# A change to a kernel

A Trainium2 kernel in Tile. Each change is traced through the code before it is run; then its result is given, and at the end why.

## The inputs

From the reference program:

~~~python
D_MODEL = 1024
BATCH = 1
SEQ = 1024
DEPTH = 1
CHUNK = 64
D_MIX = D_MODEL
EPS = 1e-6
GM_WIDTH = D_MIX // 4
GM_HEADS = 4
GM_HEAD_DIM = GM_WIDTH // GM_HEADS
GM_BLOCK = 128
CV_WIDTH = D_MIX // 4
CV_KERNEL = 31
DN_WIDTH = D_MIX // 2
DN_HEAD_DIM = 128
DN_HEADS = DN_WIDTH // DN_HEAD_DIM
DN_CONV = 4
D_FF = -(-8 * D_MODEL // (3 * 256)) * 256
SPLIT_SIZES = (GM_WIDTH, GM_WIDTH, CV_WIDTH, CV_WIDTH,
               DN_WIDTH, DN_WIDTH, DN_WIDTH, DN_WIDTH, DN_HEADS, DN_HEADS)
D_PROJ = 2 * GM_WIDTH + 2 * CV_WIDTH + 4 * DN_WIDTH + 2 * DN_HEADS
kernel_name = "hybrid_gmlp_conv_deltanet_block"
_first_inputs = setup_inputs
_narrow_inputs = setup_inputs
~~~

The reference program's inputs, by name, type and shape:

~~~text
x: float32 [1, 1024, 1024]
mix_norm_g: float32 [1, 1024]
w_in: float32 [1, 1024, 3080]
gm_ln_g: float32 [1, 256]
gm_ln_b: float32 [1, 256]
gm_ws: float32 [1, 4, 128, 128]
gm_bs: float32 [1, 4, 128]
cv_dw_w: float32 [1, 31, 256]
cv_dw_b: float32 [1, 256]
cv_ln_g: float32 [1, 256]
cv_ln_b: float32 [1, 256]
dn_conv_w: float32 [1, 4, 1536]
dn_a_log: float32 [1, 4]
dn_dt_bias: float32 [1, 4]
dn_norm_g: float32 [1, 128]
w_out: float32 [1, 1024, 1024]
ffn_norm_g: float32 [1, 1024]
w_gate: float32 [1, 1024, 2816]
w_up: float32 [1, 1024, 2816]
w_down: float32 [1, 2816, 1024]
final_norm_g: float32 [1024]
~~~

## The kernel

This version passes the check below. Parts that the changes do not touch are left out, as marked.

~~~python
from contextlib import ExitStack
import concourse.bass as bass
import concourse.tile as tile
from concourse import mybir
from concourse.masks import make_identity, make_upper_triangular
from concourse._compat import with_exitstack
F32 = mybir.dt.float32
F32R = mybir.dt.float32r
BF16 = mybir.dt.bfloat16
AF = mybir.ActivationFunctionType
ALU = mybir.AluOpType
PSUM = bass.MemoryType.PSUM
DRAM = bass.MemoryType.DRAM
P = 128
T = 1024
D = 1024
H = 512
KT = 8
NC = 8
NH = 4
WARM = 8
EPS = 1e-6
NEG = -1e30
FT = 22
GROUP = 8
LAST = 16
V_MIXG, V_FFNG, V_FING = 0, 8, 16
V_DWB, V_LNG, V_LNB, V_NG, V_BS = 24, 26, 28, 30, 31
V_CONV, V_DW = 35, 83
V_ALL = 145
@with_exitstack
def tile_kernel(ctx: ExitStack, tc: tile.TileContext, xT, wt, wub, wv, wout, wg, wu, wd, wdl,
                vecs, rows, wsT, out):
    nc = tc.nc
    PE, ACT, DVE, POOL = nc.tensor, nc.scalar, nc.vector, nc.gpsimd
    const = ctx.enter_context(tc.tile_pool(name="const", bufs=1))
    wp = ctx.enter_context(tc.tile_pool(name="wp", bufs=3))
    kqp = ctx.enter_context(tc.tile_pool(name="kqp", bufs=4))
    c4p = ctx.enter_context(tc.tile_pool(name="c4p", bufs=4))
    dp = ctx.enter_context(tc.tile_pool(name="dp", bufs=50))
    cvp = ctx.enter_context(tc.tile_pool(name="cvp", bufs=3))
    fp = ctx.enter_context(tc.tile_pool(name="fp", bufs=3))
    sp = ctx.enter_context(tc.tile_pool(name="sp", bufs=2))
    dram = ctx.enter_context(tc.tile_pool(name="dram", bufs=1, space=DRAM))
    pmm = ctx.enter_context(tc.tile_pool(name="pmm", bufs=4, space=PSUM))
    paux = ctx.enter_context(tc.tile_pool(name="paux", bufs=3, space=PSUM))
    pmisc = ctx.enter_context(tc.tile_pool(name="pmisc", bufs=1, space=PSUM))
    def dt(name, dtype=F32):
        return dp.tile([P, H], dtype, tag="d", name=name)
    def d3(name, dtype=F32):
        return dp.tile([P, NH, P], dtype, tag="d", name=name)
    def ft(name):
        return fp.tile([P, H], F32, tag="f", name=name)
    def c4(name, shape):
        return c4p.tile(shape, F32, tag="c4", name=name)
    def mm_ps(name):
        return pmm.tile([P, H], F32, tag="mm", name=name)
    def aux3(name):
        return paux.tile([P, NH, P], F32, tag="aux", name=name)
    def aux(name):
        return paux.tile([P, H], F32, tag="aux", name=name)
    def misc3(name):
        return pmisc.tile([P, NH, P], F32, tag="misc", name=name)
    def misc(name):
        return pmisc.tile([P, H], F32, tag="misc", name=name)
    def f32(ap):
        return ap.bitcast(F32)
    def split(src, name):
        hi, lo = dt(f"{name}_h", F32R), dt(f"{name}_l", F32R)
        ACT.copy(hi, src)
        DVE.tensor_tensor(lo, src, f32(hi), op=ALU.subtract)
        return hi, lo
    vec = const.tile([P, V_ALL], F32, name="vec")
# ... lines 74 to 76 left out
    ident = const.tile([P, P], F32, name="ident")
    packs = [dt(f"pack{i}") for i in range(2)]
    npack = 0
    def small(n=1):
        nonlocal npack
        if npack % 16 + n > 16:
            npack += 16 - npack % 16
        t, o = packs[npack // 16], (npack % 16) * 32
        npack += n
        v = t[:, o:o + 32 * n]
        return v.rearrange("p (c h) -> p c h", h=32 * n // NC)
    make_identity(nc, ident)
    make_upper_triangular(nc, tri, val=1.0, diag=True)
    ones = const.tile([P, P], F32, name="ones")
    DVE.memset(ones, 1.0)
    ps = misc("clock")
    for i in range(WARM):
        PE.matmul(ps[:, 0:P], lhsT=ones, rhs=ones, start=True, stop=True)
    epsc = const.tile([P, 1], F32, name="epsc")
    DVE.memset(epsc, EPS)
    ACT.copy(const.tile([P, 1], F32, name="first"), epsc)
    xh, xl = [[None, None] for _ in range(KT)], [[None, None] for _ in range(KT)]
    WH = 528
    def split_w(raw, name):
        n = raw.shape[1]
        hi, lo = (wp.tile([P, WH], F32R, tag=g, name=f"{name}_{g[0]}", bufs=6)[:, 0:n] for g in ("hi", "lo"))
        ACT.copy(hi, raw)
        DVE.tensor_tensor(lo, raw, f32(hi), op=ALU.subtract)
        return hi, lo
    def load_raw(src, name, n=1024):
        raw = wp.tile([P, 1024], F32, tag="raw", name=f"{name}_r", bufs=2)
        nc.sync.dma_start(raw[:, 0:n], src)
        return raw
    def load_w(src, name):
        raw = load_raw(src, name)
        return [split_w(raw[:, i * H:(i + 1) * H], f"{name}{i}") for i in range(2)]
    def cols(w, part, c):
        return w[c // H][part][:, c % H:c % H + P]
    PASSES = ((0, 0), (0, 1), (1, 0))
    NS = 3
    w0 = [[[wp.tile([P, WH], F32R, tag=g, name=f"w0{h}{i}_{g[0]}", bufs=6)[:, 0:H] for g in ("hi", "lo")]
           for i in range(2)] for h in range(NS)]
    w0t = [kqp.tile([P, 2, 1024], F32, tag="kq", name=f"w0r{i}") for i in range(2)]
    w0r = [w0t[h // 2][:, h % 2] for h in range(NS)]
    ps0 = [[(mm_ps if h < 2 else aux)(f"pk{h}{hf}") for hf in range(2)] for h in range(NS)]
    for kt in range(KT):
        raw = c4(f"xraw{kt}", [P, T])
# ... lines 124 to 137 left out
        for hf in range(2):
# ... lines 139 to 144 left out
        sqk = cvp.tile([P, T], F32, tag="cv", name=f"sqx{kt}")
# ... lines 146 to 150 left out
    def k_outer(kt):
        for h in range(NS):
            for a, b in PASSES:
                for hf in range(2):
                    PE.matmul(ps0[h][hf], lhsT=cols(w0[h], a, kt * P), rhs=(xh, xl)[b][kt][hf],
                              start=(kt == 0 and a + b == 0), stop=(kt == KT - 1 and a == 1))
# ... lines 157 to 159 left out
    rowc = const.tile([P, 8], F32, name="rowc")
    r = const.tile([P, NC], F32, name="r")
    rbc = [dt(f"rbc{i}") for i in range(2)]
    def token_sums(parts, w, name):
        ps = misc(f"ss{name}")
        for j, t in enumerate(parts):
            for i in range(w // P):
                PE.matmul(ps[:, i:i + 1], lhsT=t[:, i * P:(i + 1) * P], rhs=ones[:, 0:1], start=(i + j == 0),
                          stop=(j == len(parts) - 1), skip_group_check=True)
        return ps
    rt = const.tile([P, NC], F32, name="rt")
    ACT.activation(rt, token_sums([sqx], T, "x")[:, 0:NC], AF.Sqrt, bias=epsc, scale=1.0 / D)
    DVE.reciprocal(r, rt)
    for hf in range(2):
        ps = (misc3, aux3)[hf](f"rb{hf}")
# ... lines 175 to 182 left out
    def proj(wtile, name):
        ps = [mm_ps(f"{name}_{hf}") for hf in range(2)]
        for kt in range(KT):
            for a, b in PASSES:
                for hf in range(2):
                    proj.last = PE.matmul(ps[hf], lhsT=cols(wtile, a, kt * P), rhs=(xh, xl)[b][kt][hf],
                                          start=(kt == 0 and a + b == 0), stop=(kt == KT - 1 and a == 1))
        return ps
    def conv4_in(ps, name):
        pre = c4(f"pre{name}", [P, T + 4])
        POOL.memset(pre[:, 0:4], 0.0)
        for hf in range(2):
            DVE.tensor_tensor(pre[:, 4 + hf * H:4 + (hf + 1) * H], ps[hf], rbc[hf], op=ALU.mult)
        return pre
    def conv4(pre, ct, name):
        acc = c4(f"acc{name}", [P, T])
        w = lambda m: vec[:, V_CONV + 4 * ct + m:V_CONV + 4 * ct + m + 1]
        DVE.tensor_scalar(acc, pre[:, 1:1 + T], w(0), None, op0=ALU.mult)
        for m in range(1, 4):
            DVE.scalar_tensor_tensor(acc, pre[:, 1 + m:1 + m + T], w(m), acc, op0=ALU.mult, op1=ALU.add)
        return acc
    def cv_in(j, pg, pa):
        y = cvp.tile([P, T + 30], F32, tag="cv", name=f"cy{j}")
        POOL.memset(y[:, 0:30], 0.0)
        for hf in range(2):
            hs = slice(hf * H, (hf + 1) * H)
            g = ft(f"cg{j}{hf}")
            DVE.tensor_tensor(g, pg[hf], rbc[hf], op=ALU.mult)
            ACT.activation(g, g, AF.Sigmoid)
            DVE.tensor_tensor(g, g, rbc[hf], op=ALU.mult)
            DVE.tensor_tensor(y[:, 30 + hf * H:30 + (hf + 1) * H], pa[hf], g, op=ALU.mult)
        return y
    kh = [kqp.tile([P, NH, H], F32, tag="kq", name=f"k{i}") for i in range(2)]
    qh = [kqp.tile([P, NH, H], F32, tag="kq", name=f"q{i}") for i in range(2)]
    sums = [small(), small()]
    KTd = dram.tile([NC, P, NH, P], F32, name="KTd")
    def qk_head(pre, h, which):
        dst = (qh, kh)[which]
        acc = conv4(pre, 4 * which + h, f"{which}{h}")
        for hf in range(2):
# ... lines 223 to 226 left out
            for i in range(NH):
                junk = sp.tile([P, P], BF16, name="junk")
# ... lines 229 to 237 left out
    Md = dram.tile([P, NC * NH, P], F32, name="Md")
# ... lines 239 to 244 left out
    UGd = dram.tile([2, P, NH, 256], F32, name="UGd")
    wparts = [split_w(load_raw(wub[i], f"wub{i}", WH)[:, 0:WH], f"wub{i}") for i in range(4)]
    for c in range(NC):
        hf, i = divmod(c, NH)
        ps = mm_ps(f"pu{c}")
# ... lines 250 to 266 left out
    DVE.tensor_scalar(s1, e, 2.0, None, op0=ALU.add)
    DVE.reciprocal(s1, s1)
    DVE.tensor_tensor(s1, s1, e, op=ALU.mult)
    s2 = small()
    DVE.tensor_tensor(s2, s1, s1, op=ALU.mult)
# ... lines 272 to 275 left out
    DVE.scalar_tensor_tensor(pl, pl, 1.0, s1, op0=ALU.add, op1=ALU.mult)
    DVE.tensor_scalar(z, z, 0.0, None, op0=ALU.max)
    DVE.scalar_tensor_tensor(pl, pl, 2.0, z, op0=ALU.mult, op1=ALU.add)
    ea = const.tile([P, NH], F32, name="ea")
# ... lines 280 to 284 left out
    DVE.tensor_scalar(beta, beta, 1.0, None, op0=ALU.add)
    DVE.reciprocal(beta, beta)
    ssk = small()
    DVE.tensor_scalar(ssk, sums[1], EPS, None, op0=ALU.add)
    bk = small()
    DVE.reciprocal(bk, ssk)
    DVE.tensor_tensor(bk, bk, beta, op=ALU.mult)
# ... lines 292 to 296 left out
    gps = paux.tile([P, 2, NC, NH], F32, tag="aux", name="gps")
# ... lines 298 to 311 left out
    Gd = dram.tile([NC * NH, P], F32, name="Gd")
    grow = paux.tile([NC * NH, P], F32, tag="aux", name="grow")
# ... lines 314 to 318 left out
    LTd = dram.tile([P, NC * NH, P], F32, name="LTd")
    QKd = dram.tile([NC, P, NH, P], F32, name="QKd")
    VSd = dram.tile([NC, P, NH, P], F32, name="VSd")
    def blocks_of(t, b):
        bs = slice(32 * b, 32 * b + 32)
        return t[bs, :, bs].rearrange("j u i -> u j i")
    DTs = []
    for c in range(NC):
        DT = d3(f"DT{c}")
        nc.sync.dma_start(DT, Gd[c * NH:(c + 1) * NH].rearrange("(o h) i -> o h i", o=1).to_broadcast([P, NH, P]))
        POOL.affine_select(out=DT, in_=DT, compare_op=ALU.is_ge, fill=NEG, base=0,
                           pattern=[[0, NH], [1, P]], channel_multiplier=-1)
# ... lines 331 to 335 left out
    for c in range(NC):
        hf, i = divmod(c, NH)
        cs = slice(i * P, (i + 1) * P)
        us = slice(c * NH, (c + 1) * NH)
        DT = DTs[c]
# ... lines 341 to 348 left out
        POOL.tensor_tensor(lt, lt, DT, op=ALU.mult)
        nc.sync.dma_start(LTd[:, us], lt)
    blk = c4("blk", [P, 32, 32])
# ... lines 352 to 370 left out
        hf, i = divmod(c, NH)
# ... lines 372 to 375 left out
        DVE.tensor_tensor(DTs[c], pq, DTs[c], op=ALU.mult)
        nc.sync.dma_start(QKd[c], DTs[c])
    for h in range(NH):
        ps = proj(load_w(wt[12 + h], f"wv_{h}"), f"pv_{h}")
        acc = conv4(conv4_in(ps, f"v{h}"), 8 + h, f"v{h}")
        ACT.activation(acc, acc, AF.Silu)
        for hf in range(2):
            pt = aux3(f"vt{h}{hf}")
            for i in range(NH):
                c = hf * NH + i
                PE.transpose(pt[:, i], acc[:, c * P:(c + 1) * P], ident)
            t = d3(f"vs{h}{hf}")
            DVE.tensor_tensor(t, pt, sk[:, hf * NH:(hf + 1) * NH, h:h + 1].to_broadcast([P, NH, P]), op=ALU.mult)
            nc.sync.dma_start(VSd[hf * NH:(hf + 1) * NH, :, h].rearrange("c p v -> p c v"), t)
    def prep(c):
        hf, i = divmod(c, NH)
# ... lines 392 to 405 left out
        W = sp.tile([P, NH, 64], F32, tag="W", name="W")[:, :, 0:32]
        for k in up:
            ACT.copy(W[k], pw[k, :, 0:32])
        pm = aux3(f"pm{c}")
        for h in range(NH):
# ... lines 411 to 421 left out
        W2 = sp.tile([P, NH, 64], F32, tag="W", name="W2")
        ACT.copy(W2[64:128], pw[64:128, :, 0:64])
        pm = aux3(f"pm2{c}")
        for h in range(NH):
# ... lines 426 to 430 left out
    def yc_out(hf):
        yc[hf] = kqp.tile([P, NH, H], F32, tag="kq", name=f"yc{hf}")
        for h in range(NH):
            ps = aux3(f"yc{h}{hf}")
            for i2 in range(NH):
                PE.transpose(ps[:, i2], qh[hf][:, h, i2 * P:(i2 + 1) * P], ident)
            ACT.activation(yc[hf][:, h], ps.rearrange("p a b -> p (a b)"), AF.Copy, scale=vec[:, V_NG:V_NG + 1])
    so = small()
    rr = small()
    S = None
    ready = prep(0)
    for c in range(NC):
        hf, i = divmod(c, NH)
# ... lines 444 to 460 left out
        if c < NC - 1:
# ... lines 462 to 464 left out
            S = d3(f"Sn{c}")
            if c == 0:
                DVE.tensor_copy(S, pS)
            else:
                for h in range(NH):
                    DVE.scalar_tensor_tensor(S[:, h], So[:, h], egl[:, c, h:h + 1], pS[:, h],
# ... lines 471 to 481 left out
        if c > 0:
            DVE.tensor_tensor(o, po, o, op=ALU.add)
        else:
            ACT.copy(o, po)
        for h in range(NH):
            junk = sp.tile([P, P], BF16, name="junk")
# ... lines 488 to 496 left out
        if c == NH:
            yc_out(0)
            sg1 = kqp.tile([P, NH, H], F32, tag="kq", name="sg1")
    pg = proj(load_w(wt[3], "wcg1"), "pcg1")
    ycv.append(cv_in(1, pg, proj(load_w(wt[1], "wca1"), "pca1")))
    yab = dram.tile([2, 2, P, H], F32, name="yab")
    def rstd_of(dst, mvt, name):
        t = const.tile([P, NC], F32, name=f"sd{name}")
        ACT.activation(t, mvt[:, :, 1], AF.Sqrt, bias=epsc)
        DVE.reciprocal(dst, t)
    wsm = fp.tile([P, NH, P], F32, tag="f", name="wsm")
    nc.sync.dma_start(wsm, wsT)
    for h in range(NH):
        POOL.affine_select(out=wsm[:, h], in_=wsm[:, h], compare_op=ALU.is_ge, fill=0.0, base=0,
                           pattern=[[1, P]], channel_multiplier=-1)
    wparts = [w for i in range(2) for w in load_w(wv[i], f"wv{i}")]
    ug = [c4(f"ugr{i}", [P, NH, 256]) for i in range(2)]
    for hf in range(2):
        nc.sync.dma_start(ug[hf], UGd[hf])
    vg = [c4(f"vg{i}", [P, NH, 256]) for i in range(2)]
    mv = const.tile([P, NC, 2], F32, name="mv")
    for c in range(NC):
        hf, i = divmod(c, NH)
        ps = mm_ps(f"pv{c}")
        for kt in range(KT):
            hi, lo = wparts[kt // 2]
            o = (kt % 2) * 256
            for a, b in ((xh, hi), (xl, hi), (xh, lo)):
                PE.matmul(ps[:, 0:256], lhsT=a[kt][hf][:, i * P:(i + 1) * P], rhs=b[:, o:o + 256],
                          start=(kt == 0 and a is xh and b is hi), stop=(kt == KT - 1 and b is lo))
        ACT.activation(vg[hf][:, i], ps[:, 0:256], AF.Gelu, scale=r[:, c:c + 1])
        st = sp.tile([P, 6], F32, name="st")
        DVE.bn_stats(st, vg[hf][:, i])
        DVE.bn_aggr(mv[:, c], st)
    def gating():
        gr = const.tile([P, NC], F32, name="gr")
        rstd_of(gr, mv, "g")
        for c in range(NC):
            hf, i = divmod(c, NH)
            DVE.tensor_scalar(vg[hf][:, i], vg[hf][:, i], mv[:, c, 0:1], gr[:, c:c + 1],
                              op0=ALU.subtract, op1=ALU.mult)
        for hf in range(2):
            POOL.tensor_tensor(vg[hf], vg[hf], rowb[:, None, 0:256].to_broadcast([P, NH, 256]), op=ALU.mult)
# ... lines 540 to 549 left out
        for kt in range(2):
            for hf in range(2):
# ... lines 552 to 554 left out
                y = ft(f"yat{kt}{hf}")
                ACT.copy(y, ps.rearrange("p a b -> p (a b)"))
                nc.sync.dma_start(yab[kt, hf], y)
    for h in range(NH):
        ps = proj(load_w(wt[16 + h], f"wg_{h}"), f"pg_{h}")
        for hf in range(2):
            t = sg1[:, h] if hf else ft(f"sg{h}")
            DVE.tensor_tensor(t, ps[hf], rbc[hf], op=ALU.mult)
            ACT.activation(t, t, AF.Silu)
# ... lines 564 to 569 left out
    mvc = const.tile([P, NC, 2], F32, name="mvc")
    cr = const.tile([P, NC], F32, name="cr")
    sdc = const.tile([P, NC], F32, name="sdc")
    ca = [cvp.tile([P, T], F32, tag="cv", name=f"ca{j}") for j in range(2)]
    for j in range(2):
        for hf in range(2):
# ... lines 576 to 581 left out
    def conv_out(hf):
        cc = slice(hf * NH, (hf + 1) * NH)
        ytk = c4(f"ytk{hf}", [P, NH, 256])
        for i2 in range(2):
            ps = misc3(f"cvt{hf}{i2}")
            for i in range(2):
                c = hf * NH + 2 * i2 + i
                for j in range(2):
                    PE.transpose(ps[:, 2 * i + j], ca[j][:, c * P:(c + 1) * P], ident)
            ACT.copy(ytk[:, 2 * i2:2 * i2 + 2], ps.rearrange("p (a b) c -> p a (b c)", a=2))
            for i in range(2 * i2, 2 * i2 + 2):
                st = sp.tile([P, 6], F32, name="st")
# ... lines 594 to 597 left out
        for i in range(NH):
            c = hf * NH + i
            DVE.tensor_scalar(ytk[:, i], ytk[:, i], mvc[:, c, 0:1], cr[:, c:c + 1], op0=ALU.subtract, op1=ALU.mult)
        ys = []
        for j in range(2):
# ... lines 603 to 612 left out
    X1d = dram.tile([KT, 2, P, H], F32, name="X1d")
    HB = KT // 2
    def block(tiles):
        return [t[:, i] for t in tiles for i in range(t.shape[1])]
    def split_b(blk, k, src):
        ACT.copy(blk[0][k], src)
        DVE.tensor_tensor(blk[1][k], src, f32(blk[0][k]), op=ALU.subtract)
    def mix_in(hf):
        for kt in range(2):
            t = c4(f"ya{kt}{hf}", [P, H])
            nc.sync.dma_start(t, yab[kt, hf])
            mix[hf][kt] = split(t, f"mya{kt}{hf}")
        for h in range(NH):
            if hf == 1:
                POOL.tensor_tensor(yc[1][:, h], yc[1][:, h], sg1[:, h], op=ALU.mult)
            mix[hf][4 + h] = split(yc[hf][:, h], f"myc{h}{hf}")
    def mix_conv(hf):
        for kt, y in enumerate(conv_out(hf)):
            mix[hf][2 + kt] = split(y, f"myb{kt}{hf}")
    def out_mm(ps, n, hf, wtile, kts):
        for kt in kts:
            for a, b in PASSES:
                out_mm.last = PE.matmul(ps, lhsT=cols(wtile, a, kt * P), rhs=mix[hf][kt][b],
                                        start=(kt == 0 and a + b == 0), stop=(kt == 3 and a == 1))
    def token_scale(ps, w, name):
        n = w // P
        t = sp.tile([P, NH], F32, tag="ts", name=f"ts{name}")[:, 0:n]
        ACT.activation(t, ps[:, 0:n], AF.Sqrt, bias=epsc, scale=1.0 / D)
        DVE.reciprocal(t, t)
        rb = misc(f"rw{name}")
        for i in range(n):
            PE.matmul(rb[:, i * P:(i + 1) * P], lhsT=t[:, i:i + 1].to_broadcast([P, P]), rhs=ident,
                      start=(i == 0), stop=True, skip_group_check=True)
        return rb
    def warm(t):
        j = sp.tile([P, 1], F32, tag="warm", name="warm")
        ACT.activation(j, t[:, 0:1], AF.Sqrt)
    def scale(hf, n):
        t = x1[hf][n]
        DVE.scalar_tensor_tensor(t, t, vec[:, V_FFNG + n:V_FFNG + n + 1], rh[hf], op0=ALU.mult, op1=ALU.mult)
    def block_h2(n0, src):
        bt = [block([kqp.tile([P, HB, H], F32R, tag="kq", name=f"b{n0}{i}")]) for i in range(2)]
        for k in range(HB):
            scale(0, n0 + k)
            split_b(bt, k, src[n0 + k])
        return bt
    b0, b1 = x1
    sq, rh = {}, {}
    mix_in(0)
    mix_conv(0)
    for hf in range(2):
        acc = ft(f"sqa{hf}")
        n = 0
        for grp in ((3, 1, 1, 1, 1, 1) if hf == 0 else (1,) * KT):
            ns = range(n, n + grp)
            pss = [mm_ps(f"po{hf}{m}") for m in ns]
# ... lines 669 to 671 left out
            for ps, m, wtile in zip(pss, ns, wts):
                out_mm(ps, m, hf, wtile, (2, 3))
            if hf == 1 and n == 1:
                with tc.issue_after(out_mm.last.ins):
                    rh[0] = token_scale(token_sums(sq[0], H, "x0"), H, "x0")
                B11, B21 = (block_h2(n0, b0) for n0 in (0, HB))
            for ps, m in zip(pss, ns):
                dst = x1[hf][m] = dt(f"x1{hf}{m}")
                xr = ft(f"xr{hf}{m}")
                nc.sync.dma_start(xr, xT[m, :, hf * H:(hf + 1) * H])
                DVE.tensor_tensor(dst, ps, xr, op=ALU.add)
                nc.sync.dma_start(X1d[m, hf], dst)
                if m == 0:
                    ACT.activation(acc, dst, AF.Square)
                    warm(acc)
                else:
                    ACT.activation(xr, dst, AF.Square)
                    if m < KT - 1 or hf == 0:
                        POOL.tensor_tensor(acc, acc, xr, op=ALU.add)
            n += grp
            if n == 3 and hf == 0:
                mix_in(1)
            if n == 6 and hf == 0:
                mix_conv(1)
        sq[hf] = (acc, xr) if hf else (acc,)
    def product(ps, w, blk, first, last):
        for k in range(HB):
            for a, b in PASSES:
                PE.matmul(ps, lhsT=w[a][:, k * P:(k + 1) * P], rhs=blk[b][k], start=(first and k == 0 and a + b == 0),
                          stop=(last and k == HB - 1 and a == 1), skip_group_check=True)
    class Matrix:
        def __init__(self, src, f, name, blk):
            self.src, self.f, self.name, self.blk, self.row = src, f, name, blk, {}
        def load(self, i):
            self.row[i] = load_raw(self.src[self.f + i], f"{self.name}{i}")
        def part(self, i, j):
            return self.row[i][:, j * H:(j + 1) * H]
        def weights12(self):
            n = self.name
            self.w1, self.w2 = split_w(self.part(0, 0), f"w1{n}"), split_w(self.part(0, 1), f"w2{n}")
        def begin(self, mid=None):
            n = self.name
            self.X, Y = mm_ps(f"X{n}"), aux(f"Y{n}")
            product(self.X, self.w1, self.blk["B11"], True, False)
            if mid:
                mid()
            self.c11 = dt(f"c11{n}")
            ACT.copy(self.c11, self.X)
            product(Y, self.w2, self.blk["B21"], True, True)
            DVE.tensor_tensor(self.c11, Y, self.c11, op=ALU.add)
        def sums(self):
            n = self.name
            a11, a12, a21, a22 = (self.part(i, j) for i in range(2) for j in range(2))
            self.s1, self.s2, self.s3 = (dt(f"s{i}{n}") for i in range(1, 4))
            POOL.tensor_tensor(self.s1, a21, a22, op=ALU.add)
            POOL.tensor_tensor(self.s2, self.s1, a11, op=ALU.subtract)
            POOL.tensor_tensor(self.s3, a11, a21, op=ALU.subtract)
        def weights65(self):
            self.w6, self.w5 = split_w(self.s2, f"w6{self.name}"), split_w(self.s1, f"w5{self.name}")
        def weights74(self):
            self.w7, self.w4 = split_w(self.s3, f"w7{self.name}"), split_w(self.part(1, 1), f"w4{self.name}")
        def weights3(self, eng=None):
            (eng or POOL).tensor_tensor(self.s2, self.part(0, 1), self.s2, op=ALU.subtract)
            self.w3 = split_w(self.s2, f"w3{self.name}")
        def weights(self):
            self.sums()
            self.weights65()
            self.weights74()
            self.weights3()
        def product5(self):
            self.Z = aux(f"Z{self.name}")
            product(self.Z, self.w5, self.blk["T1"], True, False)
        def product6(self):
            product(self.X, self.w6, self.blk["T2"], False, False)
            self.c12 = dt(f"c12{self.name}")
            ACT.copy(self.c12, self.X)
        def product7(self):
            product(self.X, self.w7, self.blk["T3"], False, False)
            self.c22 = dt(f"c22{self.name}")
            ACT.copy(self.c22, self.X)
            DVE.tensor_tensor(self.c22, self.Z, self.c22, op=ALU.add)
        def end(self):
            product(self.X, self.w4, self.blk["T4"], False, True)
            product(self.Z, self.w3, self.blk["B22"], False, True)
            DVE.tensor_tensor(self.c12, self.Z, self.c12, op=ALU.add)
        def product3(self):
            self.W = misc(f"W{self.name}")
            product(self.W, self.w3, self.blk["B22"], True, True)
        def end4(self):
            product(self.X, self.w4, self.blk["T4"], False, True)
            for ps in (self.Z, self.W):
                DVE.tensor_tensor(self.c12, ps, self.c12, op=ALU.add)
    ffn = {"B11": B11, "B21": B21}
    seq = [Matrix(src, 2 * p, f"{n}{p}", ffn) for p in range(FT // 2) for src, n in ((wg, "g"), (wu, "u"))]
    def first(m, mid=None):
        m.load(0)
        if isinstance(m, Down):
            m.load(1)
        m.weights12()
        m.begin(mid)
    def rest(m, both=False):
        for i in range(0 if both else 2 if isinstance(m, Down) else 1, 2):
            m.load(i)
        m.weights()
    def sums1():
        sq[1] = token_sums(sq[1], H, "x1")
    T1, T2, T4 = (ffn.setdefault(t, [[None] * HB for i in range(2)]) for t in ("T1", "T2", "T4"))
    def split_d(blk, k, src, name):
        blk[0][k], blk[1][k] = split(src, f"{name}{k}")
    def tiles_b22(name):
        return [block([c4p.tile([P, 2, H], F32R, tag="c4", name=f"B22{name}{i}{j}") for j in range(2)])
                for i in range(2)]
    def tiles_t3(name):
        return [block([cvp.tile([P, 2, H], F32R, tag="cv", name=f"T3h{name}{i}") for i in range(2)]),
                block([cvp.tile([P, 2, H], F32R, tag="cv", name=f"T3l{name}")])
                + [dt(f"T3l{name}{k}", F32R) for k in range(2)]]
    for m in (seq[1], seq[2], seq[3]):
        m.load(0)
        m.weights12()
    m = seq[0]
    seq[1].begin(sums1)
    rh[1] = token_scale(sq[1], H, "x1")
    for i in range(2):
        m.load(i)
    m.sums()
    m.weights12()
    for k in range(HB):
        scale(1, k)
        (POOL if k % 2 else DVE).tensor_tensor(b0[k], b1[k], b0[k], op=ALU.subtract)
        split_d(T1, k, b0[k], "T1")
    m.weights65()
    seq[2].begin()
    for k in range(HB):
        scale(1, HB + k)
        DVE.tensor_tensor(b0[k], b1[HB + k], b0[k], op=ALU.subtract)
        split_d(T2, k, b0[k], "T2")
    seq[3].begin()
    B22 = ffn["B22"] = tiles_b22("")
    for k in range(HB):
        split_b(B22, k, b1[HB + k])
    m.weights3()
    m.weights74()
    m.begin()
    T3 = ffn["T3"] = tiles_t3("")
    for k in range(HB):
        POOL.tensor_tensor(b1[k], b1[HB + k], b1[k], op=ALU.subtract)
        split_b(T3, k, b1[k])
    m.product5()
    m.product6()
    m.product3()
    for k in range(HB):
        POOL.tensor_tensor(b0[HB + k], b0[HB + k], b0[k], op=ALU.subtract)
        split_d(T4, k, b0[HB + k], "T4")
    ff = {}
    FFd = dram.tile([FT, 2, P, H], F32, name="FFd")
    def gate_out(g):
        for t in (g.c11, g.c22, g.c12):
            ACT.activation(t, t, AF.Silu)
        g.c21 = dt(f"c21{g.name}")
        ACT.activation(g.c21, g.X, AF.Silu)
    def up_out(g, u):
        f = g.f
        DVE.tensor_tensor(g.c21, u.X, g.c21, op=ALU.mult)
        for a, b in ((g.c11, u.c11), (g.c22, u.c22), (g.c12, u.c12)):
            DVE.tensor_tensor(a, a, b, op=ALU.mult)
        for i, hf, t in ((0, 0, g.c11), (1, 1, g.c22), (1, 0, g.c21), (0, 1, g.c12)):
            nc.sync.dma_start(FFd[f + i, hf], t)
    class Down(Matrix):
        def load(self, j):
            self.row[j] = load_raw(self.src[j, self.f // 2], f"{self.name}{j}")
        def part(self, i, j):
            return self.row[j][:, i * H:(i + 1) * H]
        def acc(self, i, hf):
            t = dt(f"xa{self.name}{i}{hf}")
            nc.sync.dma_start(t, X1d[self.f + i, hf])
            return t
        def put(self, i, hf, t):
            nc.sync.dma_start(X1d[self.f + i, hf], t)
        def begin(self, mid=None):
            n = self.name
            self.X, Y = mm_ps(f"X{n}"), aux(f"Y{n}")
            self.x11, self.x12 = self.acc(0, 0), self.acc(0, 1)
            product(self.X, self.w1, self.blk["B11"], True, False)
            c = dt(f"c11{n}")
            ACT.copy(c, self.X)
            product(Y, self.w2, self.blk["B21"], True, True)
            DVE.tensor_tensor(self.x11, Y, self.x11, op=ALU.add)
            POOL.tensor_tensor(self.x11, self.x11, c, op=ALU.add)
            self.put(0, 0, self.x11)
        def product6(self):
            product(self.X, self.w6, self.blk["T2"], False, False)
            DVE.tensor_tensor(self.x12, self.X, self.x12, op=ALU.add)
        def product7(self):
            product(self.X, self.w7, self.blk["T3"], False, False)
            self.x22, self.x21 = self.acc(1, 1), self.acc(1, 0)
            c = dt(f"c22{self.name}")
            ACT.copy(c, self.X)
            DVE.tensor_tensor(self.x22, self.Z, self.x22, op=ALU.add)
            POOL.tensor_tensor(self.x22, self.x22, c, op=ALU.add)
            self.put(1, 1, self.x22)
        def end(self):
            product(self.X, self.w4, self.blk["T4"], False, True)
            DVE.tensor_tensor(self.x21, self.X, self.x21, op=ALU.add)
            self.put(1, 0, self.x21)
            product(self.Z, self.w3, self.blk["B22"], False, True)
            DVE.tensor_tensor(self.x12, self.Z, self.x12, op=ALU.add)
            self.put(0, 1, self.x12)
    class Group:
        def __init__(self, gi):
            self.gi, self.blk, self.raw = gi, {}, [[None] * GROUP for hf in range(2)]
        def load(self, k):
            for hf in range(2):
                t = self.raw[hf][k] = dt(f"fr{self.gi}{k}{hf}")
                nc.sync.dma_start(t, FFd[GROUP * self.gi + k, hf])
        def first_rows(self, n):
            src = self.raw[0][n * HB:(n + 1) * HB]
            bt = self.blk[("B11", "B21")[n]] = [
                block([kqp.tile([P, HB, H], F32R, tag="kq", name=f"fb{self.gi}{n}{i}")]) for i in range(2)]
            for k in range(HB):
                split_b(bt, k, src[k])
        def t1(self):
            b0, b1 = self.raw
            T = self.blk["T1"] = [[None] * HB for i in range(2)]
            for k in range(HB):
                (POOL if k % 2 else DVE).tensor_tensor(b0[k], b1[k], b0[k], op=ALU.subtract)
                split_d(T, k, b0[k], f"fT1{self.gi}")
        def t2(self):
            b0, b1 = self.raw
            T = self.blk["T2"] = [[None] * HB for i in range(2)]
            for k in range(HB):
                (POOL if k % 2 else DVE).tensor_tensor(b0[k], b1[HB + k], b0[k], op=ALU.subtract)
                split_d(T, k, b0[k], f"fT2{self.gi}")
        def t3(self):
            b0, b1 = self.raw
            T = self.blk["T3"] = tiles_t3(f"f{self.gi}")
            B = self.blk["B22"] = tiles_b22(f"f{self.gi}")
            for k in range(HB):
                POOL.tensor_tensor(b1[k], b1[HB + k], b1[k], op=ALU.subtract)
                split_b(T, k, b1[k])
            for k in range(HB):
                split_b(B, k, b1[HB + k])
        def t4(self):
            b0, b1 = self.raw
            T = self.blk["T4"] = [[None] * HB for i in range(2)]
            for k in range(HB):
                POOL.tensor_tensor(b0[HB + k], b0[HB + k], b0[k], op=ALU.subtract)
                split_d(T, k, b0[HB + k], f"fT4{self.gi}")
    groups = [Group(gi) for gi in range(LAST // GROUP)]
    opener = {}
    for gr in groups:
        opener[len(seq)] = gr
        seq += [Down(wd[2 * gr.gi:2 * gr.gi + 2], n, f"d{gr.gi}{n}", gr.blk) for n in range(0, KT, 2)]
    raws = {}
    def load_late(f, hf):
        raws[f, hf] = dt(f"fr{f}{hf}")
        nc.sync.dma_start(raws[f, hf], FFd[f, hf])
    def split_late(f, hf):
        ff[f, hf] = split(raws[f, hf], f"ff{f}{hf}")
    def down(ps, terms, hf, first=True, last=True, cs=slice(0, H)):
        for i, (wtile, c, f) in enumerate(terms):
            for a, b in PASSES:
                PE.matmul(ps[:, 0:cs.stop - cs.start], lhsT=cols(wtile, a, c), rhs=ff[f, hf][b][:, cs],
                          start=(first and i + a + b == 0), stop=(last and i == len(terms) - 1 and a == 1),
                          skip_group_check=True)
    def group_terms(n, wtile):
        return [(wtile, (n % 2) * H + k * P, LAST + k) for k in range(4)]
    xf = {}
    def last_tiles():
        for hf in range(2):
            for i in range(2):
                t = kqp.tile([P, HB, H], F32, tag="kq", name=f"xf{hf}{i}")
                for k in range(HB):
                    xf[HB * i + k, hf] = t[:, k]
        for n in range(KT):
            for hf in range(2):
                nc.sync.dma_start(xf[n, hf], X1d[n, hf])
    def open_late(n):
        ps = mm_ps(f"pdl{n}0")
        down(ps, group_terms(n, wlate[n & 6]), 0, last=False)
        return ps
    for i, m in enumerate(seq):
        nxt = seq[i + 1] if i + 1 < len(seq) else None
        new = opener.get(i + 1)
        if nxt is None:
            for k in range(6):
                load_late(LAST + k, 0)
        elif i + 4 in opener or i + 3 in opener:
            gr = opener.get(i + 4) or opener.get(i + 3)
            for k in range(HB):
                gr.load(k + (0 if i + 4 in opener else HB))
        if i > 0:
            m.product6()
            if new:
                new.first_rows(0)
            m.product5()
            if new:
                new.first_rows(1)
        m.product7()
        if new:
            new.t1()
        if nxt is None:
            for k in range(4):
                split_late(LAST + k, 0)
            wlate = {n: load_w(wd[LAST // 4, n // 2], f"wd{n}") for n in (0, 2)}
            opened = [open_late(0)]
        elif i >= 3:
            first(nxt)
        if new:
            new.t2()
        if nxt is not None:
            rest(nxt, i < 3)
        if 0 < i < 3:
            m.product3()
        if i < 3:
            m.end4()
        else:
            m.end()
        if new:
            new.t3()
            new.t4()
        if i < FT:
            if i % 2 == 0:
                gate_out(m)
                g = m
            else:
                up_out(g, m)
    last_tiles()
    for k in range(6):
        load_late(LAST + k, 1)
    for k in (4, 5):
        split_late(LAST + k, 0)
    for k in range(6):
        split_late(LAST + k, 1)
    opened += [open_late(n) for n in (1, 2, 3)]
    def load_d(src, name):
        raw = load_raw(src, name)
        return [split(raw[:, j * H:(j + 1) * H], f"{name}{j}") for j in range(2)]
    wl = load_d(wdl[0], "wdl0")
    wlate[4] = load_w(wd[LAST // 4, 2], "wd4")
    wl = wl + load_d(wdl[1], "wdl1")
    wlate[6] = load_d(wd[LAST // 4, 3], "wd6")
    def finish(c0, c1, sums):
        hf, w = c0 // H, c1 - c0
        cs = slice(c0 - hf * H, c1 - hf * H)
        rb = token_scale(token_sums(sums, w, f"f{c0}"), w, f"f{c0}")
        if c0 != H:
            rs = ft(f"rs{c0}")
            ACT.copy(rs[:, 0:w], rb[:, 0:w])
        yield
        for n in range(0, KT, 2):
            t = dp.tile([P, 2, w], F32, tag="d", name=f"out{n}{c0}") if w == 256 else None
            for i in range(2):
                o, x, g = t[:, i] if w == 256 else dt(f"out{n + i}{c0}"), xf[n + i, hf][:, cs], vec[:, V_FING + n + i:V_FING + n + i + 1]
                if n + i in (0, 2, 4) and c0 != H:
                    ACT.activation(x, x, AF.Copy, scale=g)
                    POOL.tensor_tensor(o, x, rs[:, 0:w], op=ALU.mult)
                else:
                    DVE.scalar_tensor_tensor(o, x, g, rb[:, 0:w], op0=ALU.mult, op1=ALU.mult)
                if w != 256:
# ... lines 1031 to 1035 left out
    for c0, c1 in ((0, H), (H, H + H // 2), (H + H // 2, T)):
        hf, w = c0 // H, c1 - c0
        cs = slice(c0 - hf * H, c1 - hf * H)
        acc = dt(f"sqf{c0}")
        apart = KT - 2 if c1 == T else KT
        parts = [acc]
        for j, n in enumerate(range(KT)):
            terms = [(wl, n * 2 * P + k * P, LAST + 4 + k) for k in range(2)]
            if n < 4 and c0 == 0:
                ps = opened[n]
                down(ps, terms, hf, first=False)
            else:
                ps = mm_ps(f"pdl{n}{c0}")
                down(ps, group_terms(n, wlate[n & 6]) + terms, hf, cs=cs)
            dst = xf[n, hf][:, cs]
            added = DVE.tensor_tensor(dst, ps[:, 0:w], dst, op=ALU.add).ins
            if j == 0:
                ACT.activation(acc[:, 0:w], dst, AF.Square)
                if c0 == 0:
                    warm(acc)
            else:
                t = dt(f"sqt{n}{c0}")
                ACT.activation(t[:, 0:w], dst, AF.Square)
                if j < apart:
                    POOL.tensor_tensor(acc[:, 0:w], acc[:, 0:w], t[:, 0:w], op=ALU.add)
                else:
                    parts.append(t)
            if j >= 1:
                next(pend, None)
        with tc.issue_after(added):
            for _ in pend:
                pass
        pend = finish(c0, c1, parts)
    for _ in pend:
        pass
def _layout(np, i):
    def c(a):
        return np.ascontiguousarray(a)
    def tiles(w):
        k, n = w.shape
        return c(w.reshape(k // P, P, n // P, P).transpose(2, 1, 0, 3)).reshape(n // P, P, k)
    def col(a):
        return c(a.reshape(-1, P).T)
    x = i["x"][0]
    w = i["w_in"][0]
    ub = np.concatenate([w[:, 0:256], w[:, 3072:3080]], axis=1).reshape(KT, P, 264).transpose(1, 0, 2)
    wub = c(ub.reshape(P, 4, 2 * 264).transpose(1, 0, 2))
    wv = c(w[:, 256:512].reshape(2, 4, P, 256).transpose(0, 2, 1, 3)).reshape(2, P, 1024)
    d = i["w_down"][0]
    d5 = d[0:20 * P].reshape(5, 4, P, 4, 2, P)
    wd = c(d5.transpose(0, 3, 2, 4, 1, 5)).reshape(5, 4, P, 1024)
    dl = d[20 * P:].reshape(2, P, 2, 4, P)
    wdl = c(dl.transpose(2, 1, 3, 0, 4)).reshape(2, P, 1024)
# ... lines 1089 to 1094 left out
    return {
        "xT": c(x.T).reshape(KT, P, T),
        "wt": tiles(w[:, 512:3072]), "wub": wub, "wv": wv, "wout": tiles(i["w_out"][0]),
        "wg": tiles(i["w_gate"][0]), "wu": tiles(i["w_up"][0]), "wd": wd, "wdl": wdl,
        "vecs": c(vecs), "rows": c(rows), "wsT": c(i["gm_ws"][0].transpose(2, 0, 1)),
    }
def kernel(**inputs):
# ... lines 1102 to 1105 left out
    from concourse.bass_utils import run_bass_kernel_spmd as _run
    nc = _bacc.Bacc("TRN2", target_bir_lowering=False, num_devices=1)
    arrays, args = {}, []
    for name, a in _layout(_np, {k: _np.asarray(v) for k, v in inputs.items()}).items():
        arrays[f"in_{name}_dram"] = a
        args.append(nc.dram_tensor(f"in_{name}_dram", a.shape, _mybir.dt.from_np(a.dtype), kind="ExternalInput").ap())
    args.append(nc.dram_tensor("out_0_dram", (D, T), F32, kind="ExternalOutput").ap())
# ... lines 1113 to 1117 left out
~~~

## The check

Each version is built for the chip and then run in the instruction-level simulator with its race detector on. The run must end, and the outputs must be finite and agree with the reference within bounds. A version can fail by a data race, a semaphore race, a deadlock, NaN or inf, wrong values, a read of memory that it has not written, or a refusal by the build. The simulator fills memory that was never written with NaN and refuses most reads of bytes that still belong to an earlier tile. Tile gives a tile its slot at its first write; tiles of one tag take their slots in the order in which the code first writes them, while other ready work may be reordered; a deadlock over slots is found when the kernel is built.

## Change 1, to the kernel above

~~~diff
--- before.py
+++ after.py
@@ -703,7 +703,7 @@
         def __init__(self, src, f, name, blk):
             self.src, self.f, self.name, self.blk, self.row = src, f, name, blk, {}
         def load(self, i):
-            self.row[i] = load_raw(self.src[self.f + i], f"{self.name}{i}")
+            self.row[i] = load_raw(self.src[self.f[i]], f"{self.name}{i}")
         def part(self, i, j):
             return self.row[i][:, j * H:(j + 1) * H]
         def weights12(self):
@@ -762,7 +762,10 @@
             for ps in (self.Z, self.W):
                 DVE.tensor_tensor(self.c12, ps, self.c12, op=ALU.add)
     ffn = {"B11": B11, "B21": B21}
-    seq = [Matrix(src, 2 * p, f"{n}{p}", ffn) for p in range(FT // 2) for src, n in ((wg, "g"), (wu, "u"))]
+    pairs = [(GROUP * (p // HB) + p % HB + HB * i) if p < LAST // 2 else 2 * p + i
+             for p in range(FT // 2) for i in range(2)]
+    seq = [Matrix(src, pairs[2 * p:2 * p + 2], f"{n}{p}", ffn)
+           for p in range(FT // 2) for src, n in ((wg, "g"), (wu, "u"))]
     def first(m, mid=None):
         m.load(0)
         if isinstance(m, Down):
@@ -770,7 +773,7 @@
         m.weights12()
         m.begin(mid)
     def rest(m, both=False):
-        for i in range(0 if both else 2 if isinstance(m, Down) else 1, 2):
+        for i in range(0 if both else 1 + isinstance(m, Down), 2):
             m.load(i)
         m.weights()
     def sums1():
@@ -823,108 +826,98 @@
         POOL.tensor_tensor(b0[HB + k], b0[HB + k], b0[k], op=ALU.subtract)
         split_d(T4, k, b0[HB + k], "T4")
     ff = {}
-    FFd = dram.tile([FT, 2, P, H], F32, name="FFd")
+    PARTS = ("B11", "B21", "T2", "T1", "T3", "T4", "B22")
+    FFd = dram.tile([LAST // 2, len(PARTS), P, H], F32, name="FFd")
+    FLd = dram.tile([FT - LAST, 2, P, H], F32, name="FLd")
     def gate_out(g):
         for t in (g.c11, g.c22, g.c12):
             ACT.activation(t, t, AF.Silu)
         g.c21 = dt(f"c21{g.name}")
         ACT.activation(g.c21, g.X, AF.Silu)
-    def up_out(g, u):
-        f = g.f
+    def up_out(g, u, p):
         DVE.tensor_tensor(g.c21, u.X, g.c21, op=ALU.mult)
-        for a, b in ((g.c11, u.c11), (g.c22, u.c22), (g.c12, u.c12)):
+        for a, b in ((g.c11, u.c11), (g.c12, u.c12), (g.c22, u.c22)):
             DVE.tensor_tensor(a, a, b, op=ALU.mult)
-        for i, hf, t in ((0, 0, g.c11), (1, 1, g.c22), (1, 0, g.c21), (0, 1, g.c12)):
-            nc.sync.dma_start(FFd[f + i, hf], t)
+        if p >= LAST // 2:
+            for i, hf, t in ((0, 0, g.c11), (0, 1, g.c12), (1, 1, g.c22), (1, 0, g.c21)):
+                nc.sync.dma_start(FLd[g.f[i] - LAST, hf], t)
+            return
+        t1, t2, t4 = (dt(f"T{i}{p}") for i in (1, 2, 4))
+        DVE.tensor_tensor(t1, g.c12, g.c11, op=ALU.subtract)
+        DVE.tensor_tensor(t2, g.c22, t1, op=ALU.subtract)
+        DVE.tensor_tensor(g.c12, g.c22, g.c12, op=ALU.subtract)
+        DVE.tensor_tensor(t4, g.c21, t2, op=ALU.subtract)
+        for i, t in enumerate((g.c11, g.c21, t2, t1, g.c12, t4, g.c22)):
+            nc.sync.dma_start(FFd[p, i], t)
     class Down(Matrix):
         def load(self, j):
-            self.row[j] = load_raw(self.src[j, self.f // 2], f"{self.name}{j}")
+            self.row[j] = load_raw(self.src[j, self.f[0] // 2], f"{self.name}{j}")
         def part(self, i, j):
             return self.row[j][:, i * H:(i + 1) * H]
         def acc(self, i, hf):
-            t = dt(f"xa{self.name}{i}{hf}")
-            nc.sync.dma_start(t, X1d[self.f + i, hf])
-            return t
-        def put(self, i, hf, t):
-            nc.sync.dma_start(X1d[self.f + i, hf], t)
+            t = self.x[i, hf] = dt(f"xa{self.name}{i}{hf}")
+            nc.sync.dma_start(t, X1d[self.f[i], hf])
+        def put(self, i, hf):
+            if self is not seq[-1]:
+                nc.sync.dma_start(X1d[self.f[i], hf], self.x[i, hf])
+        def add(self, i, hf, ps, last=False):
+            x = self.x[i, hf]
+            DVE.tensor_tensor(x, ps, x, op=ALU.add)
+            if last:
+                self.put(i, hf)
         def begin(self, mid=None):
-            n = self.name
+            n, self.x = self.name, {}
             self.X, Y = mm_ps(f"X{n}"), aux(f"Y{n}")
-            self.x11, self.x12 = self.acc(0, 0), self.acc(0, 1)
+            self.acc(0, 0)
             product(self.X, self.w1, self.blk["B11"], True, False)
-            c = dt(f"c11{n}")
-            ACT.copy(c, self.X)
+            self.add(0, 0, self.X)
             product(Y, self.w2, self.blk["B21"], True, True)
-            DVE.tensor_tensor(self.x11, Y, self.x11, op=ALU.add)
-            POOL.tensor_tensor(self.x11, self.x11, c, op=ALU.add)
-            self.put(0, 0, self.x11)
+            self.add(0, 0, Y, True)
         def product6(self):
+            self.acc(0, 1)
             product(self.X, self.w6, self.blk["T2"], False, False)
-            DVE.tensor_tensor(self.x12, self.X, self.x12, op=ALU.add)
+            self.add(0, 1, self.X)
         def product7(self):
+            for i in range(2):
+                self.acc(1, 1 - i)
             product(self.X, self.w7, self.blk["T3"], False, False)
-            self.x22, self.x21 = self.acc(1, 1), self.acc(1, 0)
-            c = dt(f"c22{self.name}")
-            ACT.copy(c, self.X)
-            DVE.tensor_tensor(self.x22, self.Z, self.x22, op=ALU.add)
-            POOL.tensor_tensor(self.x22, self.x22, c, op=ALU.add)
-            self.put(1, 1, self.x22)
+            self.add(1, 1, self.X)
+            self.add(1, 1, self.Z, True)
         def end(self):
             product(self.X, self.w4, self.blk["T4"], False, True)
-            DVE.tensor_tensor(self.x21, self.X, self.x21, op=ALU.add)
-            self.put(1, 0, self.x21)
+            self.add(1, 0, self.X, True)
             product(self.Z, self.w3, self.blk["B22"], False, True)
-            DVE.tensor_tensor(self.x12, self.Z, self.x12, op=ALU.add)
-            self.put(0, 1, self.x12)
+            self.add(0, 1, self.Z, True)
     class Group:
         def __init__(self, gi):
-            self.gi, self.blk, self.raw = gi, {}, [[None] * GROUP for hf in range(2)]
-        def load(self, k):
-            for hf in range(2):
-                t = self.raw[hf][k] = dt(f"fr{self.gi}{k}{hf}")
-                nc.sync.dma_start(t, FFd[GROUP * self.gi + k, hf])
-        def first_rows(self, n):
-            src = self.raw[0][n * HB:(n + 1) * HB]
-            bt = self.blk[("B11", "B21")[n]] = [
-                block([kqp.tile([P, HB, H], F32R, tag="kq", name=f"fb{self.gi}{n}{i}")]) for i in range(2)]
+            self.gi, self.blk, self.raw = gi, {}, {}
+        def load(self, *parts):
+            for n in parts:
+                self.raw[n] = [dt(f"fr{n}{self.gi}{k}") for k in range(HB)]
+                for k, t in enumerate(self.raw[n]):
+                    nc.sync.dma_start(t, FFd[HB * self.gi + k, PARTS.index(n)])
+        def split(self, n):
+            name = f"{n}f{self.gi}"
+            if n in ("B11", "B21"):
+                bt = [block([kqp.tile([P, HB, H], F32R, tag="kq", name=f"{name}{i}")]) for i in range(2)]
+            elif n == "B22":
+                bt = tiles_b22(name)
+            elif n == "T3":
+                bt = tiles_t3(name)
+            else:
+                bt = [[dt(f"{name}{i}{k}", F32R) for k in range(HB)] for i in range(2)]
+            self.blk[n] = bt
             for k in range(HB):
-                split_b(bt, k, src[k])
-        def t1(self):
-            b0, b1 = self.raw
-            T = self.blk["T1"] = [[None] * HB for i in range(2)]
-            for k in range(HB):
-                (POOL if k % 2 else DVE).tensor_tensor(b0[k], b1[k], b0[k], op=ALU.subtract)
-                split_d(T, k, b0[k], f"fT1{self.gi}")
-        def t2(self):
-            b0, b1 = self.raw
-            T = self.blk["T2"] = [[None] * HB for i in range(2)]
-            for k in range(HB):
-                (POOL if k % 2 else DVE).tensor_tensor(b0[k], b1[HB + k], b0[k], op=ALU.subtract)
-                split_d(T, k, b0[k], f"fT2{self.gi}")
-        def t3(self):
-            b0, b1 = self.raw
-            T = self.blk["T3"] = tiles_t3(f"f{self.gi}")
-            B = self.blk["B22"] = tiles_b22(f"f{self.gi}")
-            for k in range(HB):
-                POOL.tensor_tensor(b1[k], b1[HB + k], b1[k], op=ALU.subtract)
-                split_b(T, k, b1[k])
-            for k in range(HB):
-                split_b(B, k, b1[HB + k])
-        def t4(self):
-            b0, b1 = self.raw
-            T = self.blk["T4"] = [[None] * HB for i in range(2)]
-            for k in range(HB):
-                POOL.tensor_tensor(b0[HB + k], b0[HB + k], b0[k], op=ALU.subtract)
-                split_d(T, k, b0[HB + k], f"fT4{self.gi}")
+                split_b(bt, k, self.raw[n][k])
     groups = [Group(gi) for gi in range(LAST // GROUP)]
     opener = {}
     for gr in groups:
         opener[len(seq)] = gr
-        seq += [Down(wd[2 * gr.gi:2 * gr.gi + 2], n, f"d{gr.gi}{n}", gr.blk) for n in range(0, KT, 2)]
+        seq += [Down(wd[2 * gr.gi:2 * gr.gi + 2], (n, n + 1), f"d{gr.gi}{n}", gr.blk) for n in range(0, KT, 2)]
     raws = {}
     def load_late(f, hf):
         raws[f, hf] = dt(f"fr{f}{hf}")
-        nc.sync.dma_start(raws[f, hf], FFd[f, hf])
+        nc.sync.dma_start(raws[f, hf], FLd[f - LAST, hf])
     def split_late(f, hf):
         ff[f, hf] = split(raws[f, hf], f"ff{f}{hf}")
     def down(ps, terms, hf, first=True, last=True, cs=slice(0, H)):
@@ -944,42 +937,50 @@
                     xf[HB * i + k, hf] = t[:, k]
         for n in range(KT):
             for hf in range(2):
-                nc.sync.dma_start(xf[n, hf], X1d[n, hf])
+                if n < KT - 2:
+                    nc.sync.dma_start(xf[n, hf], X1d[n, hf])
     def open_late(n):
         ps = mm_ps(f"pdl{n}0")
         down(ps, group_terms(n, wlate[n & 6]), 0, last=False)
         return ps
+    ahead = set()
+    def early(m):
+        first(m)
+        ahead.add(m)
     for i, m in enumerate(seq):
         nxt = seq[i + 1] if i + 1 < len(seq) else None
-        new = opener.get(i + 1)
+        new, coming = opener.get(i + 1), opener.get(i + 3)
+        if coming:
+            coming.load("B11", "B21")
+        if new:
+            new.load("T2", "T1")
         if nxt is None:
-            for k in range(6):
-                load_late(LAST + k, 0)
-        elif i + 4 in opener or i + 3 in opener:
-            gr = opener.get(i + 4) or opener.get(i + 3)
-            for k in range(HB):
-                gr.load(k + (0 if i + 4 in opener else HB))
+            last_tiles()
         if i > 0:
             m.product6()
             if new:
-                new.first_rows(0)
+                new.split("B11")
             m.product5()
             if new:
-                new.first_rows(1)
+                new.split("B21")
         m.product7()
-        if new:
-            new.t1()
         if nxt is None:
             for k in range(4):
                 split_late(LAST + k, 0)
             wlate = {n: load_w(wd[LAST // 4, n // 2], f"wd{n}") for n in (0, 2)}
             opened = [open_late(0)]
         elif i >= 3:
-            first(nxt)
+            if new:
+                early(seq[i + 2])
+                early(seq[i + 3])
+            if nxt not in ahead:
+                first(nxt)
         if new:
-            new.t2()
+            new.split("T2")
+            new.split("T1")
+            new.load("T3", "T4", "B22")
         if nxt is not None:
-            rest(nxt, i < 3)
+            rest(nxt, i < 3 or nxt in ahead)
         if 0 < i < 3:
             m.product3()
         if i < 3:
@@ -987,15 +988,19 @@
         else:
             m.end()
         if new:
-            new.t3()
-            new.t4()
+            for n in ("T3", "T4", "B22"):
+                new.split(n)
         if i < FT:
             if i % 2 == 0:
                 gate_out(m)
                 g = m
             else:
-                up_out(g, m)
-    last_tiles()
+                up_out(g, m, i // 2)
+        elif nxt is not None and i + 4 >= len(seq):
+            for k in (0, 1) if i + 4 == len(seq) else (2, 3) if i + 3 == len(seq) else (4, 5):
+                load_late(LAST + k, 0)
+    for (n, hf), t in seq[-1].x.items():
+        xf[KT - 2 + n, hf] = t
     for k in range(6):
         load_late(LAST + k, 1)
     for k in (4, 5):
~~~

### Trace

1. Hunks in order.
- `Matrix.load` indexes `self.f[i]`; `f` becomes a pair.
- `pairs` regroups gate/up row tiles; `seq` takes the pairs.
- `rest`: range start becomes `1 + isinstance(m, Down)`.
- `FFd` becomes [8, 7, P, H], new `FLd` [6, 2, P, H]; `up_out` forms T1..T4 on DVE with three new "d" tiles.
- `Down` adds straight from PSUM (`X` tag "mm", `Y`/`Z` tag "aux") into `self.x`; no `put` for `seq[-1]`.
- `Group.load`/`split` read seven parts from `FFd`; tags "d", "kq", "c4", "cv".
- `load_late` reads `FLd`; `last_tiles` skips n = 6, 7 and moves into the last trip.
- Main loop: new `early`/`ahead`, moved loads, `xf[6..7]` taken from `seq[-1].x`.

2. Indices. HB = 4, GROUP = 8. p = 0 gives (0,4), p = 3 gives (3,7), p = 4 gives (8,12), p = 7 gives (11,15), p = 8..10 give (16,17)..(20,21). Group gi, tile k reads `FFd[4*gi + k]`, rows (8gi+k, 8gi+4+k): B11 = c11, B12 = c12, B21 = c21, B22 = c22. The old T1 = b1[k] − b0[k] = c12 − c11, T2 = B22 − T1, T3 = B22 − B12, T4 = B21 − T2. `up_out` matches all four; `t1` is taken before `g.c12` is overwritten, and the store order (c11, c21, t2, t1, c12, t4, c22) matches `PARTS`. `FLd[g.f[i] - LAST]` runs 0..5. `rest` start is 0, 1 or 2 as before. The data mapping agrees with the old one.

3. Sequence. 22 Matrix entries, `opener` = {22: g0, 26: g1}, Downs at 22..29. `coming` fires at i = 19, 23; `new` at i = 21, 25. `FFd[0..7]` is written by i = 15, before the read at i = 19. `FLd` is complete at i = 21; `load_late` runs at i = 26, 27, 28 (i+4 = 30, i+3 = 30, else) for k = 0..5, ahead of `split_late` at i = 29. `xf[6+n, hf]` is replaced by four tiles of `seq[-1].x`, all written; the unloaded slices of the "kq" tiles are never read. Each new read has its writer.

4. `early` calls. At i = 21: `early(seq[23])`, `early(seq[24])`, then `first(seq[22])` as 22 is not in `ahead`. At i = 25: `early(seq[27])`, `early(seq[28])`, `first(seq[26])`. At i = 22, 23 `first` is skipped and `rest(nxt, True)` reloads both rows, so `sums` sees fresh rows. At i = 24, `first(seq[25])` runs.

5. Does tag "mm" (bufs=4) suffice at i = 21? `begin` does `self.X, Y = mm_ps(...), aux(...)`. Live X tiles: X21 (until `up_out` at the end of i = 21), X23, X24, X22: four. X20 is released by `gate_out` at i = 20. At i = 24, X25 needs X21's slot, long free. At i = 25: X25, X27, X28, X26, with X24 ended at i = 24. At i = 28 X29; at i = 29 `open_late(0)` beside X29. Four slots hold exactly, as with the existing opening of seq[1..3] and seq[0].

6. Tag "aux" (3): Z21 lives until `end`; Y23, Y24, Y22 are each released by `self.add(0, 0, Y, True)`. At most Z plus two Y; fits.

7. Tag "raw" (bufs=2) at i = 21. The rows of m = seq[21] were consumed by `rest` at i = 20 (w3 split included). Each `first` on a Down loads both rows; `weights12` splits `part(0,0)` = row[0][:, 0:H] and `part(0,1)` = row[1][:, 0:H]. Rows of 23 have no later reader since `rest` overwrites `self.row`, so they release; same for 24. Rows of 22 hold both slots until `rest(22)` in the same trip, with no raw load between. No cycle.

8. Tags "hi"/"lo" (6). At the earlies w4, w3 of seq[21] are held until `end`; w1, w2 of each early release after `begin`. Peak 2 + 2, with room for the next pair. `rest(22)` then writes w6, w5, w7, w4 (six live with the old two), and w3 waits for `end` of seq[21], whose products need nothing later on ACT or DVE. This pattern closes because PE's w4 product depends only on earlier splits.

9. Tag "kq" (4). `new.split("B11")` writes two tiles after `product6`; the old B11/B21 were last read in `begin` of seq[21] at i = 20. For g1 at i = 25: g0's blocks last read in `first(seq[25])` at i = 24. `last_tiles` at i = 29 start: g1's last read is `first(seq[29])` at i = 28. All release earlier in program order. `T3`/`B22` splits follow `m.end()`, the last reader of "cv" and "c4" tiles.

10. X1d order. `early(seq[27])` reads `X1d[2,0]`, put by seq[23] at i = 21; seq[26] reads `X1d[0,0]` put by seq[22]. `X1d[6,1]` is put at the end of i = 25, read at i = 29. `last_tiles` reads n < 6 after seq[28] ends. Tile tracks these DRAM tiles.

11. Does tag "d" (50) suffice at i = 21? Permanent: packs are last used in the scan; `rbc` after it, in the `wg_` projections, still before the FFN. FFN blocks in "d": T1 8, T2 8, T4 8, T3 low 2 = 26. Raw B11/B21 from i = 19: 8, total 34. Gate 20: c11, c12, c22, c21: 4, total 38. u21 c11: 39. `new.load("T2","T1")`: 8, total 47. `product6`: c12, 48; T2 old then releases (−8) after the product; c12 is written after it, so 40. Split B11 −4, `product5` frees T1 −8, split B21 −4: 24. `product7`: c22 +1, T3l −2: 23. Earlies: x(0,0) tiles are transient. Split T2: +8 −4, split T1: +8 −4: 31, peak 35. Load T3, T4, B22: +12 = 43. `rest(22)`: s1..s3 +3 = 46, released by splits. `end` frees T4 −8: 35. Splits: T3 +2 −4, T4 +8 −4, B22 −4: 33. `up_out` p = 10 frees the eight c tiles. Peak 47–48, under 50.

12. Trips 19–20: 26 + 8 + gate 4 + up 3 + next c11 1 + s 3 = 45. i = 25: 26 + 8 + 8 + x tiles about 3 = 45; later 8 + 16 + 12 + 3 x + 3 s = 42. i = 29: 26 + 6 late raws + 4 x = 36; T2, T1, T3l free before `split_late`. The tail holds ff 24 + wl 8 + wd6 4 + 4 x = 40 plus squares, against 36 before; `finish` is partly left out. Trips with p < 8: 26 + 8 + 3 + 1 + new rows' s, under 50.

13. PSUM reads. `add` reads X mid-group on DVE with one PSUM input, and the next `product` on X waits under Tile's bank tracking; the Trainium skill, page PSUM — Partial Sum Buffer, allows a synchronised read of a partial sum. Each X owns a bank, so later `start=True` products elsewhere leave its bits set. Sums: x11 = P1+P2, x12 = X(1,6)+Z(5,3), x22 = X(1,6,7)+Z(5), x21 = X after w4, equal to the old ones; Z is read before w3 joins.

14. Weighing. Data mapping, writers and slot counts hold. The riskiest points are "mm" at exactly four in i = 21 and 25, closed by X21 being freed in `up_out` without needing a fifth slot, and "d" peaking at 47–48 of 50 with in-order first writes. A slot deadlock is the residual risk; the forecast is a pass.

Verdict before the run: it passes the check (chance of passing: 70 in 100).

### Result

The version passed the check. It also gave the right result on a Trainium2 chip.

## Why change 1 passed

A near version deadlocked:

~~~text
DeadlockException: Deadlock detected!
Tile d040_r_8124 (needed by I-8125, InstDMACopy from kernel.py::108) is waiting for a slot of tag 'raw' of pool 'wp' (bufs=2); all of that tag's slots are held by d020_r_8081, d021_r_8083.
If the tiles on a line above must be live at the same time, raise bufs= for their tag or give some of them another tag.
  line 1118, in kernel: with _tile.TileContext(nc) as tc:
~~~

From that version to this one:

~~~diff
--- before.py
+++ after.py
@@ -774,5 +774,5 @@
         m.begin(mid)
     def rest(m, both=False):
-        for i in range(0 if both else 2 if isinstance(m, Down) else 1, 2):
+        for i in range(0 if both else 1 + isinstance(m, Down), 2):
             m.load(i)
         m.weights()
@@ -981,5 +981,5 @@
             new.load("T3", "T4", "B22")
         if nxt is not None:
-            rest(nxt, i < 3)
+            rest(nxt, i < 3 or nxt in ahead)
         if 0 < i < 3:
             m.product3()
~~~

The tightest place is tag "raw" (`bufs=2`) under the new `early` calls. At i = 21, `early(seq[23])` loads both rows of d02 and fills both slots. `early(seq[24])` then needs a slot for d040_r.

The rule: a tile holds its slot until its last use, here its last reader, and, as the check says, tiles of one tag take their slots in the order in which the code first writes them.

In the near version `rest(nxt, i < 3)` reloads nothing for a `Down`, so `m.weights()` at i = 22 still reads d020_r and d021_r. d021_r is read by the `w4` split, whose "hi"/"lo" tiles come after d04's `w1`, and `w1` needs d040_r. d020_r is last read by `sums`, whose "d" tiles come after those of d00's `sums`, and these need d000_r, a "raw" tile behind d040_r. The message names the waiter d040_r_8124 and the holders d020_r_8081 and d021_r_8083; it does not print these two closing edges, which follow from the code order.

`rest(nxt, i < 3 or nxt in ahead)` breaks the cycle. It rebinds `self.row` to fresh loads, so the early rows are last read in `weights12` and release at once. The same holds for seq[24], seq[27] and seq[28].

In the original kernel a `Down` also kept its rows from `first(nxt)` to `rest`, but no `load_raw` came between the two. That still protects seq[22], seq[25], seq[26] and seq[29]. The near deadlock was found at build, so no program reached a chip.

The trace in hindsight. The forecast was right. Steps 4 and 7 decided it: `rest` overwrites `self.row`, so the early rows release. Step 14 named "mm" and "d" as riskiest; the near run failed on "raw".

Step 9, "`m.end()`, the last reader of "cv" and "c4" tiles": T3 in "cv" is last read by `product7`; `end` reads T4 and B22.

Step 11, "frees the eight c tiles": seven, four of the gate and three of the up matrix (33 − 7 = 26). Step 12's "26 + 8 + 3 + 1" repeats this; the term is 7.

Step 11's "packs are last used in the scan" and step 12's tail count rested on left-out lines. The pass settles that "mm" and "d" suffice.

To carry over. When a change starts later loop items early, list every tile that the early call loads and find its last reader. If that reader comes after another load of the same tag, count the held tiles plus the new one against `bufs`.
